# A change to a kernel

A Trainium2 kernel in raw Bass. Each change is traced through the code before it is run; then its result is given, and at the end why.

## The inputs

From the reference program:

~~~python
D_MODEL = 1024
BATCH = 1
SEQ = 256
DEPTH = 2
DEC_BATCH = 8
DEC_SEQ = 4
PAST_LEN = 1024
PAGE_SIZE = 128
HEAD_DIM = 64
LRU_WIDTH = D_MODEL // 2
LRU_BLOCKS = 8
LRU_BLOCK_W = LRU_WIDTH // LRU_BLOCKS
LRU_C = 8.0
CONV_W = 4
SWA_HEADS = (D_MODEL // 2) // HEAD_DIM
SWA_KV_HEADS = 2
SWA_GROUP = SWA_HEADS // SWA_KV_HEADS
SWA_WINDOW = 128
EVEN_MIX = LRU_WIDTH + SWA_HEADS * HEAD_DIM
DIL_WINDOWS = (128, 512, 2048)
DIL_RATES = (1, 4, 16)
N_DIL = 3
DIL_HEADS = 8
ODD_IN = N_DIL * 3 * DIL_HEADS * HEAD_DIM
ODD_MIX = DIL_HEADS * HEAD_DIM
BAND_BLOCK = 128
N_EXPERTS = 64
N_EXPERT_GROUPS = 8
TOPK_GROUPS = 4
TOP_K = 8
D_EXPERT = 256
D_SHARED = 256
ROUTED_SCALE = 2.5
MOE_BLOCK = 128
LN_EPS = 1e-5
DEEPNORM_ALPHA = (2 * DEPTH) ** 0.25
DEEPNORM_BETA = (8 * DEPTH) ** -0.25
N_EVEN = (DEPTH + 1) // 2
N_ODD = DEPTH // 2
kernel_name = 'hybrid_lru_swa_dilated_moe_step'
F32 = jnp.float32
~~~

The reference program's inputs, by name, type and shape:

~~~text
x_prompt: float32 [1, 256, 1024]
x_sample: float32 [8, 4, 1024]
state_lru_h: float32 [1, 8, 512]
state_lru_conv: float32 [1, 8, 3, 512]
cache_swa_kv: float32 [1, 8, 128, 2, 2, 64]
cache_dil1_kv: float32 [1, 8, 128, 2, 8, 64]
cache_dil2_kv: float32 [1, 8, 512, 2, 8, 64]
cache_dil3_kv: float32 [1, 8, 1024, 2, 8, 64]
w_in_even: float32 [1, 1024, 1792]
conv_w: float32 [1, 4, 512]
conv_b: float32 [1, 512]
w_rgate: float32 [1, 8, 64, 64]
b_rgate: float32 [1, 512]
w_igate: float32 [1, 8, 64, 64]
b_igate: float32 [1, 512]
lru_lambda: float32 [1, 512]
swa_sinks: float32 [1, 8]
w_out_even: float32 [1, 1024, 1024]
w_in_odd: float32 [1, 1024, 4608]
w_out_odd: float32 [1, 512, 1024]
ln1_g: float32 [2, 1024]
ln1_b: float32 [2, 1024]
ln2_g: float32 [2, 1024]
ln2_b: float32 [2, 1024]
w_router: float32 [2, 1024, 64]
router_bias: float32 [2, 64]
w_exp_gate: float32 [2, 64, 1024, 256]
w_exp_up: float32 [2, 64, 1024, 256]
w_exp_down: float32 [2, 64, 256, 1024]
w_sh_gate: float32 [2, 1024, 256]
w_sh_up: float32 [2, 1024, 256]
w_sh_down: float32 [2, 256, 1024]
~~~

## The kernel

This version passes the check below. Parts that the changes do not touch are left out, as marked.

~~~python
from contextlib import ExitStack
import numpy as np
import concourse.bass as bass
from concourse import mybir
F32 = mybir.dt.float32
I32 = mybir.dt.int32
BF16 = mybir.dt.bfloat16
ALU = mybir.AluOpType
ACT = mybir.ActivationFunctionType
AX = mybir.AxisListType
P = 128
D = 1024
NC = D // P
NPR, NSA = 256, 32
NT = NPR + NSA
NTP = 3 * P
NB, TS = 8, 4
ROWS = (P, P, NSA)
HD = 64
NH = 8
# ... lines 21 to 26 left out
BANK = 512
# ... lines 28 to 34 left out
SEQ_S = CONVW - 1 + TS
# ... lines 36 to 80 left out
    before = (g8[None, :] < g8[:, None]).astype(np.float32).reshape(1, 64)
# ... lines 82 to 96 left out
class Chain:
    def __init__(self, eng, sem):
        self.eng, self.sem, self.n = eng, sem, 0
    def __call__(self, ins):
        self.n += 1
        ins.then_inc(self.sem, 1)
        self.eng.wait_ge(self.sem, self.n)
def slope8(h):
    return -8.0 * 2.0 ** -(h + 1)
def build(nc, a, o):
    ctx = ExitStack()
    with ctx:
        def sb(name, shape, dt=F32):
            return ctx.enter_context(nc.sbuf_tensor(name, shape, dt))
        def sem(name):
            return ctx.enter_context(nc.semaphore(name))
        def per_layer(name):
            return [sem(f"{name}_{layer}") for layer in range(2)]
        ps = ctx.enter_context(nc.psum_tensor("ps", [P, 8, BANK], F32))
        ring = sb("ring", [P, RING, SLOT])
        x_tok = sb("x_tok", [P, 3, D])
        xT = sb("xT", [P, NC, NTP])
# ... lines 119 to 123 left out
        ident, tri, ones = (square[:, i * P:(i + 1) * P] for i in range(3))
# ... lines 125 to 128 left out
        before = misc[:, iota0 + PASSES * CAP:iota0 + PASSES * CAP + 64]
        row_slope = misc[:, iota0 + PASSES * CAP + 64:iota0 + PASSES * CAP + 65]
        row_head = misc[:, MISC - NH:MISC]
        arena = sb("arena", [P, 16900])
# ... lines 133 to 152 left out
        OD, _ = cut([("qk", (2, 3, 4 * NT)), ("v", (3, 3, 512)), ("work", (5380,))])
# ... lines 154 to 156 left out
        MO, _ = cut([("x_rest2", (D,)), ("xg", (NC, P)), ("yb", (3, D // 2)), ("y_rest", (D,)),
# ... lines 158 to 165 left out
        def logits_prepare(v):
            v.memset(MO["lgt"][:, NT:NTP], 0.0).then_inc(s_pad, 1)
            v.tensor_tensor(two_eyes, ident[:, 0:NE], ident[:, NE:2 * NE], ALU.add).then_inc(s_pad, 1)
# ... lines 169 to 172 left out
        yb = MO["yb"].rearrange("p k n -> p (k n)").bitcast(BF16).rearrange("p (k n) -> p k n", k=3)
        pgt = MO["pgt"].rearrange("p q n -> p (q n)").bitcast(BF16).rearrange("p (q n) -> p q n", q=2)
# ... lines 175 to 195 left out
        def wait_slot(eng, layer, m):
            eng.wait_ge(s_ring[layer][slot_of(m)], loaded(layer, m))
            return ring[:, slot_of(m), :]
        def free_slot(ins, layer, m):
# ... lines 200 to 247 stand in the diff
        def first_part(act, L, t):
# ... lines 249 to 264 stand in the diff
                if turn < 3:
# ... lines 266 to 285 stand in the diff
                nonlocal n
                n += 1
                ins.then_inc(s_ln, 1)
                if wait:
# ... lines 290 to 321 stand in the diff
                gain(1)
# ... lines 323 to 339 stand in the diff
        s_wg0 = sem("s_wg0")
        s_wg = sem("s_wg")
        s_arg = sem("s_arg")
# ... lines 343 to 352 left out
        s_so_copied = sem("s_so_copied")
# ... lines 354 to 371 left out
        def ev_tile_pe(pe, k, chunks=range(NC)):
# ... lines 373 to 383 left out
            if NC - 1 in chunks:
                ins.then_inc(s_ep, 1)
                if k % 6 == 5 or k == 13:
                    pe.wait_ge(s_ep, k + 1)
                    pe.sem_inc(s_free[0][slot_of(m)], 1)
# ... lines 389 to 392 left out
        def ev_tile_act(act, k):
            act.wait_ge(s_ep, k + 1)
            src = ps[:, 4 + k % 2, 0:NT]
# ... lines 396 to 399 left out
            act.activation(dst, src, ACT.Copy).then_inc(s_ep_copied[0], 1)
        lru = {}
        def ev_prepare_dve(v):
# ... lines 403 to 413 left out
            v.sem_inc(s_xr, 1)
# ... lines 415 to 429 left out
            v.sem_inc(s_xr, 1)
        def ev_lru_dve(v):
            ch, st = lru["chain"], EV["st"]
            xr, xc = EV["xr"], EV["xc"]
            def conv(j):
# ... lines 435 to 438 left out
                v.tensor_copy(samp[:, :, CONVW - 1:SEQ_S],
                              ps[:, 4 + k % 2, NPR:NT].rearrange("p (b s) -> p b s", s=TS)).then_inc(s_ep_copied[1], 1)
# ... lines 441 to 446 left out
                v.sem_inc(s_conv, 1)
            def scan_input(j):
# ... lines 449 to 453 left out
                v.sem_inc(s_arg, 1)
            def scan(j):
# ... lines 456 to 458 left out
                first = slice(SAMP0 - 1, SAMP0 - 1 + SEQ_S * (NB - 1) + 1, SEQ_S)
# ... lines 460 to 462 left out
            def gated(j):
# ... lines 464 to 471 left out
                last = SAMP0 + (NB - 1) * SEQ_S
                ch(v.tensor_tensor(dst[:, NB - 1], xc[:, j, last:last + TS], g3[:, NB - 1], ALU.mult))
                v.sem_inc(s_aout, 1)
# ... lines 475 to 498 left out
        def ev_gates_act(act):
            st = EV["st"]
            for n in range(8):
# ... lines 502 to 504 left out
                act.activation(dst[:, j, :], ps[:, 4 + n % 2, 0:CW], ACT.Sigmoid,
                               bias=st[:, j, 37 + n % 2:38 + n % 2]).then_inc(s_gate_act, 1)
# ... lines 507 to 630 left out
        def prompt_dve(v, c, between={}):
# ... lines 632 to 634 left out
            def finish(qb):
# ... lines 636 to 646 left out
                if L == 0:
                    scale = scale.rearrange("p (s i) -> p i s", s=2)
                    dst = c.osb.rearrange("p (i s d) -> p i s d", i=4, s=2)
                    src = ps[:, 6, :].rearrange("p (i s d) -> p i s d", i=4, s=2)
                    scale = scale.unsqueeze(3).broadcast_to([P, 4, 2, HD])
                else:
                    dst = c.osb.rearrange("p (h d) -> p h d", h=NH)
                    src = ps[:, 6, :].rearrange("p (h d) -> p h d", h=NH)
# ... lines 655 to 678 left out
        def prompt_act(act, c, between={}):
# ... lines 680 to 686 left out
            def copy(n):
                w = c.width(n // NH)
                act.wait_ge(s_pt, 16 * L + n + 1)
                if n >= 2:
                    act.wait_ge(s_pv, 16 * L + n - 1)
                act.activation(c.pt[:, n % 2, 0:w], ps[:, 3, 0:w], ACT.Copy).then_inc(s_ptc, 1)
# ... lines 693 to 697 left out
            def turned(qb):
                act.wait_ge(s_ot, 2 * L + qb + 1)
                tile0 = 4 if L == 0 else 0
                act.activation(mixT[:, tile0:tile0 + 4, qb * P:(qb + 1) * P],
                               ps[:, 7, :].rearrange("p (i t) -> p i t", i=4), ACT.Copy).then_inc(s_otc, 1)
# ... lines 703 to 718 left out
        def ev_dec_qz(eng_copy, v):
# ... lines 720 to 723 left out
            src = EV["q"][:, :, NPR:NT].rearrange("p i (b t) -> p i b t", t=TS)
# ... lines 725 to 728 left out
            v.sem_inc(s_qz, 1)
# ... lines 730 to 784 left out
        def ev_dec_dve(v, conv, scan_input):
# ... lines 786 to 811 left out
            def outputs():
                v.wait_ge(s_od, 1)
                src = ps[:, 7, 0:256].rearrange("p (b h t) -> p b h t", h=NH, t=TS)
                for s in range(2):
                    rows = slice(HD * s, HD * s + HD)
                    for i in range(4):
                        dst = mixT[rows, 4 + i, NPR:NT].rearrange("p (b t) -> p b t", t=TS)
                        v.tensor_copy(dst, src[rows, :, 4 * s + i, :]).then_inc(s_mix[0], 1)
# ... lines 820 to 827 left out
        def ev_dec_act(act):
            def exps():
                act.wait_ge(s_sd_dve, 8)
                for g in range(2):
                    act.activation(EV["sd"][:, g, :], EV["sd"][:, g, :], ACT.Exp, bias=dec_col(g, 2), scale=SCALE,
                                   accum_out=dec_col(g, 3)).then_inc(s_sd_exp, 1)
                    act.activation(dec_col(g, 4), EV["sink"][:, 24:25], ACT.Exp, bias=dec_col(g, 2)).then_inc(s_sd_exp, 1)
            def turned():
                act.wait_ge(s_ptd, 1)
                for g in range(2):
                    act.activation(EV["ptd"][:, g, 0:P], ps[:, 7, 2 * g * P:(2 * g + 1) * P],
                                   ACT.Copy).then_inc(s_ptd_copied, 1)
                    act.activation(EV["ptd"][0:NSA, g, P:2 * P], ps[0:NSA, 7, (2 * g + 1) * P:(2 * g + 2) * P],
                                   ACT.Copy).then_inc(s_ptd_copied, 1)
# ... lines 842 to 850 left out
            return {5: exps, 8: turned, 9: lambda: ev_tile_act(act, 10), 11: gates, 12: decay_and(0),
                    13: decay_and(1, 12), 14: decay_and(2), 15: decay_and(3, 13)}
        def out_proj_pe(pe):
            w = [wait_slot(pe, 0, 3), wait_slot(pe, 0, 4)]
            def tokens(t, tiles):
                for hf in range(2):
                    for j in tiles:
                        if j < 4:
# ... lines 859 to 865 stand in the diff
                        at = j * BANK + 256 * (d % 2)
                        ins = pe.matmul(ps[32 * d:32 * d + 32, ACC_SAMPLES, 0:256], mixT[:, j, 2 * P:NT],
                                        w[d // 2][:, at:at + 256], start=j == 4, stop=j == 3)
                return ins
            pe.wait_ge(*copied_value(12))
            tokens(0, range(4, 8))
# ... lines 872 to 881 stand in the diff
        s_lg = sem("s_lg")
        s_sc = sem("s_sc")
# ... lines 884 to 889 stand in the diff
        s_sh = sem("s_sh")
        s_sy = sem("s_sy")
        s_xb = sem("s_xb")
        s_rest = sem("s_rest")
        s_pm = per_layer("s_pm")
        s_ga = per_layer("s_ga")
        s_pgt = per_layer("s_pgt")
        s_pgtc = per_layer("s_pgtc")
        s_xg = per_layer("s_xg")
# ... lines 899 to 901 left out
        s_ht = per_layer("s_ht")
        s_htc = per_layer("s_htc")
        s_dn = per_layer("s_dn")
# ... lines 905 to 910 stand in the diff
            pe.wait_ge(s_tp_copied[0], 3 * (2 * L + 2))
            pe.wait_ge(s_tp_copied[1], 3 * (2 * L + 2))
            pe.wait_ge(s_wr, 32 * (L + 1))
            for c in range(NC // 2):
                for s in range(2):
                    ins = pe.matmul(ps[NE * s:NE * s + NE, 3, 0:NT], MO["wr"][:, NC // 2 * s + c, :],
                                    xT[:, NC // 2 * s + c, 0:NT], start=c == 0, stop=c == NC // 2 - 1)
# ... lines 918 to 935 left out
        def moe_shared_pe(pe, L):
            w = wait_slot(pe, L, SHARED[L])
            wg, wu = (w[:, i * 2048:(i + 1) * 2048].rearrange("p (c n) -> p c n", c=NC) for i in range(2))
# ... lines 939 to 952 left out
        def moe_shared_down_pe(pe, L):
            w = wait_slot(pe, L, SHARED[L])
            wd = w[:, 4096:6144].rearrange("p (j n) -> p j n", j=2)
            def tokens(t, parts=range(2)):
                for j in parts:
                    for hf in range(2):
                        pe.matmul(ps[:, 2 * t + hf, :], MO["sh"][:, j, t * P:(t + 1) * P],
                                  wd[:, j, hf * BANK:(hf + 1) * BANK], start=j == 0, stop=False)
# ... lines 961 to 966 left out
            pe.wait_ge(s_disp, L + 1)
# ... lines 968 to 973 left out
            pe.sem_inc(s_free[L][slot_of(SHARED[L])], 1)
        route_chain = {}
        def moe_route_dve(v, L):
# ... lines 977 to 1011 left out
            v.sem_inc(s_sel, 1)
# ... lines 1013 to 1028 left out
        def moe_pos_dve(v, L):
# ... lines 1030 to 1032 left out
            ch(v.scalar_tensor_tensor(out=pos, in0=ps[:, 2, 0:3 * NE].rearrange("p (t e) -> p t e", t=3), scalar=1.0,
                                      in1=sel, op0=ALU.add, op1=ALU.mult))
            ch(v.tensor_scalar(pos, pos, -1.0, None, ALU.add))
            for part in range(1, 3):
# ... lines 1037 to 1042 stand in the diff
            ch(v.tensor_scalar(sm[:, 7:8], sm[:, 7:8], float(NE // 4), float(NE // 4 - 1), ALU.mult, ALU.add))
            ch(v.tensor_copy(n_iter[:, :], sm[:, 7:8]))
            v.sem_inc(s_disp, 1)
        def moe_shared_dve(v, L, j):
                v.wait_ge(s_sact, 2 * L + j + 1)
                v.wait_ge(s_sgu, 4 * L + 2 * j + 2)
                v.tensor_tensor(MO["sh"][:, j, :], MO["shg"][:, j, :], ps[:, 6 + j, 0:NT], ALU.mult).then_inc(s_sh, 1)
        def part_at(t, part):
            return 3 * t + part if t < 2 else 6 + part
# ... lines 1052 to 1058 stand in the diff
            first_part(act, L, 2)
            act.wait_ge(s_lg, 2 * L + 2)
            act.activation(MO["scores"], ps[:, 2, 0:3 * NE].rearrange("p (t e) -> p t e", t=3),
                           ACT.Sigmoid).then_inc(s_sc, 1)
            for t in range(3):
                rows = slice(0, ROWS[t])
                act.wait_ge(s_rest, 6 * L + t + 1)
                act.activation(xb[rows, part_at(t, 1)], x_rest[t][rows], ACT.Copy).then_inc(s_xb, 1)
            act.activation(xb[NSA:2 * NSA, 6], x_rest[2][0:NSA], ACT.Copy).then_inc(s_xb, 1)
            for j in range(2):
                act.wait_ge(s_sgu, 4 * L + 2 * j + 1)
                act.activation(MO["shg"][:, j, :], ps[:, 4 + j, 0:NT], ACT.Silu).then_inc(s_sact, 1)
            for t in range(3):
                act.wait_ge(s_rest, 6 * L + 3 + t + 1)
                out, rows = (xb[:, 3 * t + 2], P) if t < 2 else (xb[2 * NSA:3 * NSA, 6], NSA)
                act.activation(out, x_rest[t][0:rows], ACT.Copy).then_inc(s_xb, 1)
        def moe_rest_dve(v, L, part):
            for t in range(3):
                rows = slice(0, ROWS[t])
                v.wait_ge(s_xb, 10 * L + (t + 1, (4, 5, 7)[t])[part])
                src = by_chunk(x_rest[t][rows]) if part else x_tok[rows, t, :].rearrange("t (f c) -> t c f", c=NC)
# ... lines 1080 to 1092 stand in the diff
                    pool.tensor_copy(slots, misc[:, bass.ds(iota0 + (i // 16) * CAP, CAP)]).then_inc(s_pm[L], 1)
                    pool.tensor_copy(pos, MO["pos"][:, :, bass.ds(e, 2)]).then_inc(s_pm[L], 1)
                    pool.tensor_copy(turn_b[:, q, :, P:P + 6].rearrange("p t (k u) -> p t k u", u=2),
                                     gparts[:, :, :, bass.ds(e, 2)]).then_inc(s_pm[L], 1)
                    pool.wait_ge(s_pm[L], 6 * n + 4)
                    pool.sem_inc(s_pm[L], 1)
                    for t in range(3):
                        for u in range(2):
                            ins = pool.tensor_scalar(pm[:, q, t, u * CAP:(u + 1) * CAP], slots, pos[:, t, u:u + 1], None,
# ... lines 1102 to 1107 stand in the diff
                for k in range(7):
                    m = 3 * NSA if k == 6 else P
                    lhs = xb[0:m, k, c * P:(c + 1) * P]
                    ins = pe.matmul(ps[:, TOK_A + hf, (c % 4) * P:(c % 4 + 1) * P], lhs, pm[0:m, q, k // 3, :],
                                    start=k == 0, stop=k == 6)
            ins.then_inc(s_ga[L], 1)
        def turn_pe(pe, L, n, q):
            at = 0
            for t in range(3):
                m = ROWS[t]
                w = m + 6
                ins = pe.matmul(ps[:, WORK, at:at + w], pm[0:m, q, t, :], turn_b[0:m, q, t, P - m:P + 6],
                                start=True, stop=True)
# ... lines 1121 to 1132 stand in the diff
                                    start=c == 0, stop=c == NC - 1)
            ins.then_inc(s_gu[L], 1)
        def hidden_pe(pe, L, n):
            pe.wait_ge(s_h2[L], n + 1)
            for j in range(2):
                ins = pe.transpose(ps[:, WORK, j * P:(j + 1) * P], MO["h"][:, j * P:(j + 1) * P], ident)
            ins.then_inc(s_ht[L], 1)
        def down_pe(pe, L, n, q, it, last=False):
            pe.wait_ge(s_ring_dn[L][q], (it + 1) * 32)
            for hf in range(2):
                if not last:
                    pe.wait_ge(s_xg[L], 2 * (n + 1) + hf + 1)
                for j in range(2):
                    for u in range(2):
                        w = ring[:, slot_of(EXP0[L] + 2 * q + u), 4096:6144].rearrange("p (j n) -> p j n", j=2)
# ... lines 1148 to 1173 stand in the diff
            with eng.Fori(0, more) as i:
                step(2 * i + 1, 1, i)
                step(2 * i + 2, 0, i + 1)
            step(2 * more + 1, 1, more)
            last(2 * more + 1, 1, more)
            return more
        def moe_pairs_pe(pe, L):
# ... lines 1181 to 1188 stand in the diff
                hidden_pe(pe, L, n - 1)
                gather_pe(pe, L, n, q, 1)
                pe.wait_ge(s_htc[L], n)
                turn_pe(pe, L, n, q)
                down_pe(pe, L, n - 1, 1 - q, it if q else it - 1)
                up_pe(pe, L, n, q, it)
                scatter_pe(pe, L, n - 1, 1 - q)
            def last(n, q, it):
# ... lines 1197 to 1204 stand in the diff
            def tokens(n, hf):
                act.wait_ge(s_ga[L], 2 * n + hf + 1)
                act.activation(MO["xg"][:, 4 * hf:4 * hf + 4, :], ps[:, TOK_A + hf, :].rearrange("p (c s) -> p c s", c=4),
                               ACT.Copy).then_inc(s_xg[L], 1)
            def hidden(n):
                act.wait_ge(s_ht[L], n + 1)
                act.activation(MO["hT"], ps[:, WORK, 0:2 * P].rearrange("p (j s) -> p j s", j=2),
                               ACT.Copy).then_inc(s_htc[L], 1)
            def parts(n):
                for hf in range(2):
                    act.wait_ge(s_dn[L], 2 * n + hf + 1)
                    act.activation(yb[:, 0, hf * BANK:(hf + 1) * BANK], ps[:, TOK_A + hf, :],
                                   ACT.Copy).then_inc(s_yb[L], 1)
                for hf in range(2):
                    act.wait_ge(s_yc[L], 4 * n + hf + 1)
                    half = slice(hf * BANK, (hf + 1) * BANK)
                    act.activation(yb[:, 1, half], MO["y_rest"][:, half], ACT.Copy).then_inc(s_yb[L], 1)
            def silu(n):
                act.wait_ge(s_gu[L], n + 1)
                act.activation(MO["sg"], ps[:, WORK, 0:DE], ACT.Silu).then_inc(s_si[L], 1)
            def first(n, q, it):
                tokens(n, 0)
                tokens(n, 1)
                silu(n)
            def step(n, q, it):
                tokens(n, 0)
                hidden(n - 1)
                tokens(n, 1)
                parts(n - 1)
# ... lines 1234 to 1240 stand in the diff
            def turned(n, q):
                v.wait_ge(s_pgt[L], n + 3)
                v.tensor_copy(pgt[:, q, 0:2 * P].rearrange("p (t m) -> p t m", t=2),
                              ps[:, WORK, 0:2 * (P + 6)].rearrange("p (t m) -> p t m", t=2)[:, :, 0:P])
                v.tensor_copy(pgt[:, q, 2 * P:NT], ps[:, WORK, 2 * (P + 6):2 * (P + 6) + NSA]).then_inc(s_pgtc[L], 1)
                v.tensor_copy(MO["gsum"][:, 0:12].rearrange("p (t g) -> p t g", t=2),
                              ps[:, WORK, 0:2 * (P + 6)].rearrange("p (t m) -> p t m", t=2)[:, :, P:P + 6])
                v.tensor_copy(MO["gsum"][:, 12:18], ps[:, WORK, 2 * (P + 6) + NSA:2 * (P + 6) + NSA + 6]).then_inc(
                    s_pgtc[L], 1)
                v.wait_ge(s_pgtc[L], 2 * n + 2)
                for u in range(2):
                    rows = slice(64 * u, 64 * u + 64)
                    v.tensor_reduce(MO["own_gate"][rows, q:q + 1],
                                    MO["gsum"].rearrange("p (k u) -> p u k", u=2)[rows, u, :], AX.X,
                                    ALU.add).then_inc(s_own[L], 1)
            def outputs(n):
                for hf in range(2):
                    half = slice(hf * BANK, (hf + 1) * BANK)
                    v.wait_ge(s_yb[L], 4 * n + hf + 1)
                    v.tensor_tensor(MO["y_rest"][:, half], ps[:, TOK_A + hf, :], yb[:, 0, half],
                                    ALU.subtract).then_inc(s_yc[L], 1)
                for hf in range(2):
                    half = slice(hf * BANK, (hf + 1) * BANK)
                    v.wait_ge(s_yb[L], 4 * n + hf + 3)
                    v.tensor_tensor(yb[:, 2, half], MO["y_rest"][:, half], yb[:, 1, half],
                                    ALU.subtract).then_inc(s_yc[L], 1)
            def hidden(n, q):
                v.wait_ge(s_own[L], 2 * n + 2)
                v.wait_ge(s_si[L], n + 1)
                v.scalar_tensor_tensor(out=MO["h"], in0=MO["sg"], scalar=MO["own_gate"][:, q:q + 1],
                                       in1=ps[:, WORK, DE:2 * DE], op0=ALU.mult, op1=ALU.mult).then_inc(s_h2[L], 1)
            def first(n, q, it):
                turned(n, q)
                hidden(n, q)
            def step(n, q, it):
                turned(n, q)
# ... lines 1277 to 1283 stand in the diff
        s_kst = [sem("s_kst_0"), sem("s_kst_1")]
        s_dp = sem("s_dp")
        s_w1 = sem("s_w1")
# ... lines 1287 to 1307 left out
        xflat = xT[:, :, :].rearrange("p c t -> p (c t)")
# ... lines 1309 to 1345 left out
        def item_copied(eng, n):
            eng.wait_ge(s_op_copied[n % 2], n // 2 + 1)
# ... lines 1348 to 1350 left out
        def od_stage_pe(pe):
# ... lines 1352 to 1363 left out
            pe.wait_ge(s_tp_copied[0], 9)
            pe.wait_ge(s_tp_copied[1], 9)
            for n, (kind, a_, b_) in enumerate(OD_ITEMS):
                if n >= 2:
                    item_copied(pe, n - 2)
                bank = 2 + n % 2
                if kind == "qk":
                    m = (0, 3, 4, 5)[a_]
                    w = wait_slot(pe, 1, m).rearrange("p (c n) -> p c n", c=NC)
# ... lines 1373 to 1375 left out
                elif kind == "v" and a_ < 8:
                    quarter, t = divmod(a_, 2)
                    w = wait_slot(pe, 1, 1 + quarter // 2).rearrange("p (c n) -> p c n", c=NC)
# ... lines 1379 to 1399 left out
                for last, slots in ((("qk", 0, 5), (0,)), (("v", 8, 0), (1, 2)), (("qk", 1, 5), (3,)),
                                    (("qk", 2, 5), (4,)), (("qk", 3, 5), (5,))):
                    if (kind, a_, b_) == last:
                        pe.wait_ge(s_op, n + 1)
                        for m in slots:
                            pe.sem_inc(s_free[1][slot_of(m)], 1)
# ... lines 1406 to 1416 left out
        def od_items_copy(eng, copy, parity, start, pause):
            for n, (kind, a_, b_) in enumerate(OD_ITEMS):
                if n % 2 == parity:
                    bank = 2 + n % 2
                    eng.wait_ge(s_op, n + 1)
# ... lines 1422 to 1450 left out
        def od_stage_dve(v):
            statistics, normalise = odd_prompt_dve(v)
# ... lines 1453 to 1463 left out
        def od_stage_act(act):
            exps, copy, turned = odd_prompt_act(act)
# ... lines 1466 to 1524 left out
        def odd_prompt_dve(v):
            def statistics(n):
                _, qb, s = unit(n)
                h = 2 * unit(n)[0] + s
                w = 3 * P * (qb + 1)
                v.wait_ge(s_s, 16 + n + 1)
                if n >= 2:
                    v.wait_ge(s_pt, 16 + n - 1)
                v.scalar_tensor_tensor(out=p_s[:, n % 2, 0:w], in0=p_dist[qb], scalar=slope8(h), in1=unit_scores(n),
                                       op0=ALU.mult, op1=ALU.add).then_inc(s_sp, 1)
                v.wait_ge(s_sp, 16 + n + 1)
                v.tensor_reduce(mx1[:, n:n + 1], p_s[:, n % 2, 0:w], AX.X, ALU.max).then_inc(s_mx, 1)
                v.wait_ge(s_mx, 16 + n + 1)
                v.tensor_scalar(nb1[:, n:n + 1], mx1[:, n:n + 1], -SCALE, None, ALU.mult).then_inc(s_nb, 1)
# ... lines 1539 to 1550 left out
        def odd_prompt_act(act):
# ... lines 1552 to 1556 left out
            def copy(n):
                w = 3 * P * (unit(n)[1] + 1)
                act.wait_ge(s_pt, 16 + n + 1)
                if n >= 2:
                    act.wait_ge(s_pv, 16 + n - 1)
                act.activation(p_pt[:, n % 2, 0:w], unit_scores(n), ACT.Copy).then_inc(s_ptc, 1)
            def turned(block):
                i, qb = divmod(block, 2)
                act.wait_ge(s_ot, 2 + block + 1)
                act.activation(mixT[:, i, qb * P:(qb + 1) * P], ps[:, 6 + block % 2, P:2 * P], ACT.Copy).then_inc(s_otc, 1)
            return exps, copy, turned
        def od_dec_prepare(pool):
# ... lines 1569 to 1574 left out
            for g in range(3):
                for i in range(4):
                    src = OD["q"][:, g, i, NPR:NT].rearrange("p (b t) -> p b t", t=TS)
                    for s in range(2):
                        rows = slice(HD * s, HD * s + HD)
                        pool.tensor_copy(q8[rows, g, i, 2 * i + s], src[rows]).then_inc(s_qz1, 1)
            pool.wait_ge(s_qz1, 25)
            pool.tensor_copy(kns, OD["k"][:, :, :, NPR:NT]).then_inc(s_qz1, 1)
# ... lines 1583 to 1601 left out
        def od_dec_pe(pe):
            turn = lambda g, ck: od_dec_turn(pe, g, ck)
            for g in range(2):
                def scores(ck):
# ... lines 1606 to 1609 left out
                    bank, col, gg = (0, ck * P, 1) if ck < 4 else (1, (ck - 4) * P, 0 if ck == 4 else 2)
# ... lines 1611 to 1639 left out
                for ck in range(7):
                    ins = pe.transpose(flat[:, ck * P:(ck + 1) * P], s1[:, ck * P:(ck + 1) * P], ident)
                    if ck == 3:
                        ins.then_inc(s_p1, 1)
                pe.transpose(flat[0:3 * NSA, 7 * P:8 * P], s1[:, OLD:OLD + 3 * NSA], ident).then_inc(s_p1, 1)
# ... lines 1645 to 1654 left out
                pe.matmul(ps[:, 7, :], pt1[0:3 * NSA, 7, :], own_v, start=False, stop=True).then_inc(s_o1, 1)
                pe.wait_ge(s_o1, g + 1)
                for bb in range(4):
                    pe.sem_inc(s_free[1][slot_of(6 + 4 * g + bb)], 1)
            od_out_pe(pe, 0, range(3))
            outputs_t(pe, 1)
            wait_slot(pe, 1, 14)
            od_out_pe(pe, 0, (3,)).then_inc(s_f, 1)
# ... lines 1663 to 1669 stand in the diff
            for j in blocks:
                w = w_out[j] if j < 3 else ring[:, slot_of(14), 0:D]
                for x in range(2):
                    ins = pe.matmul(ps[0:rows, 2 * t + x, :], mixT[:, j, t * P:t * P + rows],
                                    w[:, x * BANK:(x + 1) * BANK], start=j == 0, stop=j == 3)
            return ins
        def od_samples_pe(pe):
            for j in range(4):
                w = w_out[j] if j < 3 else ring[:, slot_of(14), 0:D]
                for d in range(4):
                    ins = pe.matmul(ps[32 * d:32 * d + 32, ACC_SAMPLES, 0:256], mixT[:, j, 2 * P:NT],
                                    w[:, 256 * d:256 * d + 256], start=j == 0, stop=j == 3)
            return ins
        def outputs_t(pe, g):
            pe.wait_ge(s_sm1, 8 * g + 8)
            pe.transpose(ps[:, 4, 0:P], o_twice, ident).then_inc(s_ot1, 1)
        def od_dec_keys(eng, copy, parity, g, ck):
            if g == 0 and ck == 0:
                eng.wait_ge(s_qz1, 26)
                eng.wait_ge(s_s, 32)
            for bb in range(parity, 4, 2):
                n = 28 * g + 4 * ck + bb
                eng.wait_ge(s_kt, n + 1)
                if g or ck >= 2:
                    eng.wait_ge(s_sd1, 8 * g + max(ck - 1, 0))
                copy(kt1[:, ck % 2, bb], ps[:, 2 + n % 2, :].rearrange("p (i n) -> p i n", i=4)).then_inc(
                    s_kt_copied[parity], 1)
        def od_dec_dve(v):
            def outputs_copy(g):
                v.wait_ge(s_ot1, g + 1)
                for s in range(2):
                    rows = slice(HD * s, HD * s + HD)
                    dst = mixT[rows, 0:4, NPR + 16 * g:NPR + 16 * g + 16].rearrange("p i (b t) -> p i b t", t=TS)
                    src = ps[rows, 4, 0:P].rearrange("p (b i s t) -> p s i b t", b=4, i=4, s=2)[:, s]
                    v.tensor_copy(dst, src).then_inc(s_mix[1], 1)
# ... lines 1705 to 1736 left out
        def od_dec_act(act):
            copy = lambda dst, src: act.activation(dst, src, ACT.Copy)
            for g in range(2):
# ... lines 1740 to 1745 left out
                act.activation(s1, s1, ACT.Exp, bias=c(1), scale=SCALE, accum_out=c(2)).then_inc(s_ex1, 1)
# ... lines 1747 to 1750 left out
                act.activation(pt1[:, 0:4, :], flat[:, 0:4 * P].rearrange("p (k r) -> p k r", k=4),
                               ACT.Copy).then_inc(s_p1c, 1)
                act.wait_ge(s_p1, 2 * g + 2)
                act.activation(pt1[:, 4:7, :], flat[:, 4 * P:7 * P].rearrange("p (k r) -> p k r", k=3),
                               ACT.Copy).then_inc(s_p1c, 1)
                act.activation(pt1[0:3 * NSA, 7, :], flat[0:3 * NSA, 7 * P:8 * P], ACT.Copy).then_inc(s_p1c, 1)
# ... lines 1757 to 1767 left out
        def _(sp):
            def load(layer, m, parts):
# ... lines 1770 to 1772 left out
                for dst, src in parts:
                    sp.dma_start(dst, src).then_inc(s_ring[layer][slot_of(m)], 16)
            def shift(kind, rows):
                name, w = (("swa", P), ("dil1", WIN[0]), ("dil2", WIN[1]), ("dil3", WIN[2]))[kind]
                dst, src = o[f"{name}_kv_sample"], a[f"cache_{name}_kv"]
                for b in rows:
                    sp.dma_start(dst[0, b, 0:w - TS].rearrange("k a h d -> k (a h d)"),
                                 src[0, b, TS:w].rearrange("k a h d -> k (a h d)")).then_inc(s_copy, 16)
# ... lines 1781 to 1790 left out
            def expert(L, i, u, first=False):
# ... lines 1792 to 1799 left out
                for dst, src in (gate, up):
                    sp.dma_start(dst, src).then_inc(s_ring[L][s], 16)
                downs.append(down)
                if u % 2:
                    if not first:
                        sp.wait_ge(s_dn[L], 2 * (2 * i - 1 + q))
                    while downs:
                        dst, src = downs.pop(0)
                        sp.dma_start(dst, src).then_inc(s_ring_dn[L][q], 16)
# ... lines 1809 to 1854 left out
            def out_even(hf):
# ... lines 1856 to 1859 left out
                parts = [(dst[:, 0:4, :], w[0:512, cols].rearrange("(j p) n -> p j n", p=P))]
# ... lines 1861 to 1894 left out
            for b in range(4):
                d2 = a["cache_dil2_kv"][0, b].rearrange("(k p) a h d -> p k (a h d)", p=P)
                parts = [(ring[:, slot_of(6 + b), 0:4 * D].rearrange("p (k n) -> p k n", k=4), d2)]
# ... lines 1898 to 1995 left out
        def _(act):
# ... lines 1997 to 2002 left out
            copy = lambda dst, src: act.activation(dst, src, ACT.Copy)
# ... lines 2004 to 2111 left out
~~~

## The check

Each version is built for the chip and then run in the instruction-level simulator with its race detector on. The run must end, and the outputs must be finite and agree with the reference within bounds. A version can fail by a data race, a semaphore race, a deadlock, NaN or inf, wrong values, a read of memory that it has not written, or a refusal by the build. The simulator fills memory that was never written with NaN and refuses most reads of bytes that still belong to an earlier tile. The race detector takes semaphore waits and drains, with what follows from them, as order. Queue order serves between TensorE's matmuls and transposes, except in the row-tile case below; on another engine it does not order a compute instruction's write after an earlier compute instruction's read, whatever the distance. It also counts as data races, when nothing orders them, two engines on one PSUM bank and 32-partition quadrant, reads included; two matmuls from different row tiles of one tiling mode into one bank and quadrant; and two Pool instructions in which different Q7 cores both read or both write the same 16 partitions, the cores being counted from each operand's start partition. A wait on an engine's compute instruction covers its earlier compute instructions. Most reads of SBUF or PSUM bytes last written under another tensor's name are refused, padding included.

## Change 1, to the kernel above

~~~diff
--- before.py
+++ after.py
@@ -200,48 +200,62 @@
             ins.then_inc(s_free[layer][slot_of(m)], 1)
         s_tp = sem("s_tp")
         s_tp_copied = [sem("s_tp_copied_act"), sem("s_tp_copied_dve")]
-        IDLE = {0: (6, (3, 15, 13)), 1: (7, (15, 12, 5)), 2: (6, (3, 15, 13))}
+        IDLE = {0: (7, (0, 0, 9)), 1: (7, (15, 12, 5)), 2: (7, (8, 13, 6))}
+        LN_ORDER = ((0, 2, 1), (0, 1, 2), (0, 1, 2), (0, 1, 2))
+        def norm_order(turn):
+            return LN_ORDER[turn - 1] if turn else (0, 1, 2)
         def keep_busy(pe, bank, n):
             for _ in range(n):
                 pe.matmul(ps[:, bank, 0:P], ident, ident, start=True, stop=True)
+        def turned_block(turn, t, hf):
+            if t == 2 and turn:
+                return ps[:, 5 + hf, 0:P].rearrange("p (c t) -> p c t", t=NSA)
+            return ps[:, hf, :].rearrange("p (c t) -> p c t", t=P)[:, :, 0:ROWS[t]]
         def xt_pe(pe, turn):
-            for t in range(3):
+            for place, t in enumerate(norm_order(turn)):
                 if turn == 0:
                     pe.wait_ge(s_x, 16 * 3)
                 else:
                     bank, counts = IDLE[turn - 1]
-                    keep_busy(pe, bank, counts[t])
+                    if turn == 1:
+                        pe.wait_ge(s_so_copied, 1)
+                    keep_busy(pe, bank, counts[place])
                     wait_residual(pe, turn - 1, t)
                 for hf in range(2):
-                    n = turn * 3 + t
-                    if n:
+                    n = turn * 3 + place
+                    if n and (t < 2 or turn == 0):
                         pe.wait_ge(s_tp_copied[hf], n)
                     for j in range(4):
                         c = 4 * hf + j
                         src = x_tok[0:ROWS[t], t, :].rearrange("t (p c) -> t c p", c=NC)[:, c, :]
-                        ins = pe.transpose(ps[:, hf, j * P:j * P + ROWS[t]], src, ident[0:ROWS[t], 0:ROWS[t]])
+                        ins = pe.transpose(turned_block(turn, t, hf)[:, j, :], src, ident[0:ROWS[t], 0:ROWS[t]])
                     ins.then_inc(s_tp, 1)
         def xt_copy(eng, copy, turn, hf, blocks=range(3)):
             for t in blocks:
-                eng.wait_ge(s_tp, 2 * (turn * 3 + t) + hf + 1)
+                eng.wait_ge(s_tp, 2 * (turn * 3 + norm_order(turn).index(t)) + hf + 1)
                 m = ROWS[t]
-                src = ps[:, hf, :].rearrange("p (c t) -> p c t", t=P)[:, :, 0:m]
-                copy(xT[:, 4 * hf:4 * hf + 4, t * P:t * P + m], src).then_inc(s_tp_copied[hf], 1)
+                copy(xT[:, 4 * hf:4 * hf + 4, t * P:t * P + m], turned_block(turn, t, hf)).then_inc(s_tp_copied[hf], 1)
         ACC_SAMPLES, TOK_A, TOK_B, WORK = 4, 5, 6, 7
         s_f = sem("s_f")
         s_fsamp = sem("s_fsamp")
         s_ln = sem("s_ln")
         s_gb = sem("s_gb")
         s_rt_ln = sem("s_rt_ln")
-        LN_S, LN_R, LN_B, LN_ALL = ((3, 9, 15), (3, 7, 13)), ((5, 11, 17), (8, 14, 17)), ((6, 12, 18), (9, 15, 18)), 18
+        LN_S = ((3, 15, 9), (3, 7, 13), (3, 7, 13), (3, 7, 13))
+        LN_B = ((6, 18, 13), (9, 15, 18), (9, 15, 18), (9, 15, 18))
+        LN_ALL = 18
+        def ready(turn, t, hf=1):
+            if turn == 0:
+                return (1, 3 + hf, 2)[t]
+            return 4 + 3 * (turn - 1) + t + 1
         LN_ALL_ACT = 6
         SUM0, SUM1, MINUS_MEAN, SQUARES, ROOT, RSTD, OFFSET, EPS_COL = range(8)
         def col(t, k):
             return stats[0:ROWS[t], t, k:k + 1]
         def wait_residual(eng, turn, t):
-            eng.wait_ge(s_ln, LN_ALL * turn + LN_B[turn % 2][t])
+            eng.wait_ge(s_ln, LN_ALL * turn + LN_B[turn][t])
         def samples_act(act, turn):
-            act.wait_ge(s_f, 3 * turn + 3)
+            act.wait_ge(s_f, ready(turn, 2))
             for j in range(4):
                 act.activation(f_samp[0:NSA, 256 * j:256 * j + 256], ps[32 * j:32 * j + 32, 4, 0:256],
                                ACT.Copy).then_inc(s_fsamp, 1)
@@ -249,16 +263,17 @@
             rows = slice(0, ROWS[t])
             if t == 0:
                 act.wait_ge(s_sout, (OUT0, OUT1)[L])
+            wait_residual(act, 2 * L, t)
             act.activation(by_chunk(xb[rows, part_at(t, 0)]), x_tok[rows, t, :].rearrange("t (f c) -> t c f", c=NC),
                            ACT.Copy).then_inc(s_xb, 1)
         def ln_act(act, turn):
             act.activation(col(0, ROOT), col(0, EPS_COL), ACT.Sqrt)
             def root(t):
-                act.wait_ge(s_ln, LN_ALL * turn + LN_S[turn % 2][t])
+                act.wait_ge(s_ln, LN_ALL * turn + LN_S[turn][t])
                 m = ROWS[t]
                 act.activation(ln_scratch[0:m], x_tok[0:m, t, :], ACT.Square, bias=col(t, MINUS_MEAN),
                                accum_out=col(t, SQUARES)).then_inc(s_rt_ln, 1)
-                act.wait_ge(s_rt_ln, LN_ALL_ACT * turn + 2 * t + 1)
+                act.wait_ge(s_rt_ln, LN_ALL_ACT * turn + 2 * LN_ORDER[turn].index(t) + 1)
                 act.activation(col(t, ROOT), col(t, SQUARES), ACT.Sqrt, bias=col(t, EPS_COL),
                                scale=1 / D).then_inc(s_rt_ln, 1)
             def turned(t):
@@ -266,20 +281,20 @@
                     for hf in range(2):
                         xt_copy(act, lambda dst, src: act.activation(dst, src, ACT.Copy), turn + 1, hf, (t,))
             root(0)
-            if turn % 2:
-                samples_act(act, turn)
+            samples_act(act, turn)
+            if turn:
                 root(1)
                 turned(0)
                 root(2)
                 turned(1)
+                turned(2)
             else:
+                first_part(act, 0, 0)
+                root(2)
                 root(1)
-                samples_act(act, turn)
                 turned(0)
+                turned(2)
                 turned(1)
-                root(2)
-                first_part(act, turn // 2, 0)
-            turned(2)
         def ln_dve(v, turn):
             n = LN_ALL * turn
             def done(ins, wait=True):
@@ -290,32 +305,34 @@
                     v.wait_ge(s_ln, n)
             def centred(t):
                 return ps[0:ROWS[t], 2 * t:2 * t + 2, :].rearrange("p b n -> p (b n)")
-            def statistics(t):
+            def statistics(t, halves=range(2)):
                 m = ROWS[t]
                 z = x_tok[0:m, t, :]
-                v.wait_ge(s_f, 3 * turn + t + 1)
                 if t == 2:
                     v.wait_ge(s_fsamp, 4 * (turn + 1))
-                for hf in range(2):
+                for hf in halves:
+                    v.wait_ge(s_f, ready(turn, t, hf))
                     f, x = ps[0:m, 2 * t + hf, :], z[:, hf * BANK:(hf + 1) * BANK]
                     if t == 2:
                         f = f_samp[0:m, hf * BANK:(hf + 1) * BANK]
                     done(v.scalar_tensor_tensor(out=x, in0=x, scalar=ALPHA, in1=f, op0=ALU.mult, op1=ALU.add,
                                                 accum_out=col(t, SUM0 + hf)), hf)
+                if 1 not in halves:
+                    return
                 done(v.tensor_scalar(col(t, MINUS_MEAN), col(t, SUM0), col(t, SUM1), -1 / D, ALU.add, ALU.mult))
             def gain(t):
                 v.wait_ge(s_gb, 32 * (turn + 1))
                 done(v.scalar_tensor_tensor(out=centred(t), in0=x_tok[0:ROWS[t], t, :], scalar=col(t, MINUS_MEAN),
                                             in1=gb[0:ROWS[t], 0, :], op0=ALU.add, op1=ALU.mult), False)
             def root(t):
-                v.wait_ge(s_rt_ln, LN_ALL_ACT * turn + 2 * t + 2)
+                v.wait_ge(s_rt_ln, LN_ALL_ACT * turn + 2 * LN_ORDER[turn].index(t) + 2)
                 done(v.reciprocal(col(t, RSTD), col(t, ROOT)))
             def bias(t):
                 done(v.scalar_tensor_tensor(out=x_tok[0:ROWS[t], t, :], in0=centred(t), scalar=col(t, RSTD),
                                             in1=gb[0:ROWS[t], 1, :], op0=ALU.mult, op1=ALU.add), False)
             statistics(0)
             gain(0)
-            if turn % 2:
+            if turn:
                 statistics(1)
                 root(0)
                 bias(0)
@@ -323,17 +340,21 @@
                 statistics(2)
                 root(1)
                 bias(1)
+                gain(2)
+                root(2)
+                bias(2)
             else:
                 root(0)
                 bias(0)
-                statistics(1)
+                statistics(2)
+                statistics(1, (0,))
+                gain(2)
+                root(2)
+                bias(2)
+                statistics(1, (1,))
                 gain(1)
                 root(1)
                 bias(1)
-                statistics(2)
-            gain(2)
-            root(2)
-            bias(2)
         s_ep = sem("s_ep")
         s_ep_copied = [sem("s_ep_copied_act"), sem("s_ep_copied_dve")]
         s_ev_par = sem("s_ev_par")
@@ -859,7 +880,8 @@
                             pe.wait_ge(s_aout, j + 1)
                         ins = pe.matmul(ps[:, 2 * t + hf, :], mixT[:, j, t * P:(t + 1) * P],
                                         w[hf][:, j * BANK:(j + 1) * BANK], start=j == 4, stop=j == 3)
-                return ins
+                    if 0 in tiles and (t or hf):
+                        ins.then_inc(s_f, 1)
             def samples(tiles):
                 for j in tiles:
                     for d in range(4):
@@ -872,10 +894,10 @@
             tokens(1, range(4, 8))
             samples(range(4, 8))
             ev_states_pe(pe)
-            tokens(0, range(4)).then_inc(s_f, 1)
-            tokens(1, range(4)).then_inc(s_f, 1)
+            tokens(0, range(4))
             samples(range(4)).then_inc(s_f, 1)
-            pe.wait_ge(s_f, 3)
+            tokens(1, range(4))
+            pe.wait_ge(s_f, 4)
             for m in (3, 4):
                 pe.sem_inc(s_free[0][slot_of(m)], 1)
         s_wr = sem("s_wr")
@@ -884,6 +906,7 @@
         s_rt = per_layer("s_rt")
         s_sel = sem("s_sel")
         s_ps = sem("s_ps")
+        s_pos = sem("s_pos")
         s_disp = sem("s_disp")
         s_sgu = sem("s_sgu")
         s_sact = sem("s_sact")
@@ -905,6 +928,8 @@
         s_yb = per_layer("s_yb")
         s_yc = per_layer("s_yc")
         s_own = per_layer("s_own")
+        s_plast = sem("s_plast")
+        pgt_last = MO["wr"].rearrange("p c e -> p (c e)")[:, 0:NT]
         def iterations(eng):
             return eng.value_load(n_iter[0:1, 0:1], min_val=NE // 4 - 1, max_val=PASSES * NE // 4 - 1)
         def moe_route_pe(pe, L):
@@ -1037,6 +1062,7 @@
                 v.tensor_copy(pos[NSA * part:NSA * (part + 1), 2, :], pos[0:NSA, 2, :]).then_inc(s_rt[L], 1)
                 ch.n += 1
             v.wait_ge(s_rt[L], ch.n)
+            v.sem_inc(s_pos, 1)
             ch(v.tensor_reduce(sm[:, 6:7], ps[:, 2, 3 * NE:4 * NE], AX.X, ALU.max))
             ch(v.tensor_scalar(sm[:, 8:8 + PASSES], thresholds, sm[:, 6:7], None, ALU.is_lt))
             ch(v.tensor_reduce(sm[:, 7:8], sm[:, 8:8 + PASSES], AX.X, ALU.add))
@@ -1052,7 +1078,8 @@
         def by_chunk(v):
             return v.rearrange("t (c f) -> t c f", c=NC)
         def moe_act_head(act, L):
-            first_part(act, L, 1)
+            for t in range(L ^ 1, 2):
+                first_part(act, L, t)
             act.activation(col(0, OFFSET), col(0, EPS_COL), ACT.Sigmoid)
             act.wait_ge(s_lg, 2 * L + 1)
             act.activation(MO["lgt"][:, 0:NT], ps[:, 3, 0:NT], ACT.Copy).then_inc(s_sc, 1)
@@ -1080,13 +1107,15 @@
                 v.tensor_tensor(by_chunk(x_rest[t][rows]), src, by_chunk(xb[rows, part_at(t, part)]),
                                 ALU.subtract).then_inc(s_rest, 1)
         def moe_pairs_pool(pool, L):
-            pool.wait_ge(s_disp, L + 1)
+            pool.wait_ge(s_pos, L + 1)
             pool.sem_inc(s_pgt[L], 2)
             cur = MO["cur"]
-            with pool.Fori(0, iterations(pool) + 1) as i:
+            def slots_of(i, first=False):
                 for q in range(2):
                     n = 2 * i + q
                     pool.wait_ge(s_pgt[L], n + 1)
+                    if not first:
+                        pool.wait_ge(s_ga[L], 2 * n - 2)
                     pool.sem_inc(s_pm[L], 1)
                     e = (i % 16) * 4 + 2 * q
                     slots, pos = cur[:, q, 0:CAP], cur[:, q, CAP:CAP + 6].rearrange("p (t u) -> p t u", u=2)
@@ -1102,6 +1131,10 @@
                                                      ALU.is_equal)
                     ins.then_inc(s_pm[L], 1)
                     pool.wait_ge(s_pm[L], 6 * n + 6)
+            slots_of(0, True)
+            pool.wait_ge(s_disp, L + 1)
+            with pool.Fori(1, iterations(pool) + 1) as i:
+                slots_of(i)
         def gather_pe(pe, L, n, q, hf):
             pe.wait_ge(s_pm[L], 6 * n + 6)
             for c in range(4 * hf, 4 * hf + 4):
@@ -1121,12 +1154,14 @@
                 at += w
             ins.then_inc(s_pgt[L], 1)
         def up_pe(pe, L, n, q, it):
-            pe.wait_ge(s_xg[L], 2 * n + 2)
+            pe.wait_ge(s_xg[L], 2 * n + 1)
             pe.wait_ge(s_pgtc[L], 2 * n + 2)
             for u in range(2):
                 s = slot_of(EXP0[L] + 2 * q + u)
                 pe.wait_ge(s_ring[L][s], static_dma[L][s] + (it + 1) * 32)
             for c in range(NC):
+                if c == NC // 2:
+                    pe.wait_ge(s_xg[L], 2 * n + 2)
                 for u in range(2):
                     w = ring[:, slot_of(EXP0[L] + 2 * q + u), 0:4096].rearrange("p (g c n) -> p c g n", g=2, c=NC)
                     ins = pe.matmul(ps[64 * u:64 * u + CAP, WORK, :], MO["xg"][:, c, u * CAP:(u + 1) * CAP], w[:, c],
@@ -1148,26 +1183,32 @@
                         ins = pe.matmul(ps[64 * u:64 * u + CAP, TOK_A + hf, :], MO["hT"][:, j, 64 * u:64 * u + CAP],
                                         w[:, j, hf * BANK:(hf + 1) * BANK], start=j == 0, stop=j == 1)
                 ins.then_inc(s_dn[L], 1)
-        def scatter_pe(pe, L, n, q, last=False):
+        def scatter_pe(pe, L, n, q):
             def samples():
                 for part in range(3):
                     for d in range(4):
-                        ins = pe.matmul(ps[32 * d:32 * d + 32, ACC_SAMPLES, 0:256], pgt[:, q, 2 * P:NT],
-                                        yb[:, part, 256 * d:256 * d + 256], start=False, stop=last and part == 2)
-                return ins
+                        pe.matmul(ps[32 * d:32 * d + 32, ACC_SAMPLES, 0:256], pgt[:, q, 2 * P:NT],
+                                        yb[:, part, 256 * d:256 * d + 256], start=False, stop=False)
             pe.wait_ge(s_yc[L], 4 * n + 4)
-            if not last:
-                samples()
+            samples()
             for t in range(2):
                 for part in range(3):
                     for hf in range(2):
-                        ins = pe.matmul(ps[:, 2 * t + hf, :], pgt[:, q, t * P:(t + 1) * P],
+                        pe.matmul(ps[:, 2 * t + hf, :], pgt[:, q, t * P:(t + 1) * P],
                                         yb[:, part, hf * BANK:(hf + 1) * BANK], start=False,
-                                        stop=last and part == 2)
-                if last:
-                    ins.then_inc(s_f, 1)
-            if last:
-                samples().then_inc(s_f, 1)
+                                        stop=False)
+        def scatter_last_pe(pe, L, n, q):
+            pe.wait_ge(s_plast, L + 1)
+            for t in range(2):
+                for hf in range(2):
+                    pe.wait_ge(s_yb[L], 4 * n + hf + 1)
+                    ins = pe.matmul(ps[:, 2 * t + hf, :], pgt_last[:, t * P:(t + 1) * P],
+                                    MO["y_rest"][:, hf * BANK:(hf + 1) * BANK], start=False, stop=True)
+                ins.then_inc(s_f, 1)
+            for d in range(4):
+                ins = pe.matmul(ps[32 * d:32 * d + 32, ACC_SAMPLES, 0:256], pgt_last[:, 2 * P:NT],
+                                MO["y_rest"][:, 256 * d:256 * d + 256], start=False, stop=True)
+            ins.then_inc(s_f, 1)
         def over_pairs(eng, L, first, step, last):
             more = iterations(eng)
             first(0, 0, 0)
@@ -1181,8 +1222,8 @@
             pe.wait_ge(s_xb, 10 * (L + 1))
             def first(n, q, it):
                 gather_pe(pe, L, n, q, 0)
+                turn_pe(pe, L, n, q)
                 gather_pe(pe, L, n, q, 1)
-                turn_pe(pe, L, n, q)
                 up_pe(pe, L, n, q, it)
             def step(n, q, it):
                 gather_pe(pe, L, n, q, 0)
@@ -1197,8 +1238,7 @@
                 hidden_pe(pe, L, n)
                 pe.wait_ge(s_htc[L], n + 1)
                 down_pe(pe, L, n, q, it, True)
-                keep_busy(pe, WORK, 11)
-                scatter_pe(pe, L, n, q, True)
+                scatter_last_pe(pe, L, n, q)
             over_pairs(pe, L, first, step, last)
         def moe_pairs_act(act, L):
             act.wait_ge(s_disp, L + 1)
@@ -1234,7 +1274,10 @@
                 silu(n)
             def last(n, q, it):
                 hidden(n)
-                parts(n)
+                for hf in range(2):
+                    act.wait_ge(s_dn[L], 2 * n + hf + 1)
+                    act.activation(MO["y_rest"][:, hf * BANK:(hf + 1) * BANK], ps[:, TOK_A + hf, :],
+                                   ACT.Copy).then_inc(s_yb[L], 1)
             over_pairs(act, L, first, step, last)
         def moe_pairs_dve(v, L):
             v.wait_ge(s_disp, L + 1)
@@ -1277,7 +1320,7 @@
                 outputs(n - 1)
                 hidden(n, q)
             def last(n, q, it):
-                outputs(n)
+                v.tensor_copy(pgt_last, pgt[:, q, :]).then_inc(s_plast, 1)
             over_pairs(v, L, first, step, last)
         s_op = sem("s_op")
         s_op_copied = [sem("s_op_copied_act"), sem("s_op_copied_dve")]
@@ -1663,7 +1706,7 @@
             od_out_pe(pe, 1, (3,)).then_inc(s_f, 1)
             pe.wait_ge(s_mix[1], 4)
             od_samples_pe(pe).then_inc(s_f, 1)
-            pe.wait_ge(s_f, 6 + 3)
+            pe.wait_ge(s_f, ready(2, 2))
             pe.sem_inc(s_free[1][slot_of(14)], 1)
         def od_out_pe(pe, t, blocks):
             rows = ROWS[t]
~~~

### Trace

1. Hunks in order.
 - `IDLE`, `LN_ORDER`, `turned_block`, `xt_pe`, `xt_copy`: idle bank 7; sample block turned in banks 5 and 6; first norm's block order 0, 2, 1.
 - `LN_S`, `LN_B`, `ready`: new thresholds for `s_ln` and `s_f`.
 - `samples_act`, `first_part`: new waits.
 - `ln_act`, `ln_dve`: order changed, `statistics` can run by halves.
 - `out_proj_pe`: four `s_f` increments instead of three.
 - `s_pos`, `s_plast`, `pgt_last` (in `MO["wr"]`): new.
 - `moe_act_head`: block 0 of layer 1 moves here.
 - `moe_pairs_pool`: first trip peeled, waits `s_pos`, adds an `s_ga` wait.
 - `up_pe`: `s_xg` wait split.
 - `scatter_pe` loses its last case; `scatter_last_pe` is added, from fp32 `y_rest` and `pgt_last`.
 - `first` (PE) and the three `last` functions; `od_dec_pe`'s `s_f` wait.

2. `s_f` in turn 0. `if 0 in tiles and (t or hf)` skips only t=0, hf=0. So block 0 gives 1, samples 2, block 1 gives 3 and 4. `ready(0, …)` is `(1, 3 + hf, 2)[t]`, which agrees. Turn 1 expects 5, 6, 7: `scatter_last_pe` increments after t=0, t=1 and the samples. Turn 2 expects 8, 9, 10, the odd stage's three increments, and its wait is `ready(2, 2)` = 4+3+3 = 10. Turn 3 expects 11 to 13. Counts hold.

3. `s_ln` in turn 0, by hand: statistics(0) 1-3, gain 4, root 5, bias 6; statistics(2) 7-9; half of statistics(1) 10; gain(2) 11, root 12, bias 13; other half 14, mean 15; gain 16, root 17, bias 18. `LN_S[0]` = (3, 15, 9) and `LN_B[0]` = (6, 18, 13) match. For later turns: 3; gain 4; 7; root 8; bias 9; gain(1) 10; 13; root 14; bias 15; 16, 17, 18. Those match (3, 7, 13) and (9, 15, 18).

4. Is a `SUM0` of block 1 read before it lands? Count 10 carries no wait of its own, but `root(2)` waits 12 and the second half waits 14, then the mean reads it. The Trainium skill's VectorE page warns that same-engine read-after-write needs a semaphore; these waits supply it.

5. `s_rt_ln` in turn 0. Block 2 has index 1: ACT waits 3 and reaches 4, and DVE waits 2*1+2 = 4. Block 1 gives 5 and 6. ACT runs root(0), samples_act, first_part, root(2), root(1); DVE needs exactly that order. `first_part` waits count 6, which DVE reaches with root(0) alone. No cycle appears in the printed lines; the producer behind `s_sout` is left out.

6. Transposes in turn 1. Place 0 waits `s_tp_copied` ≥ 3, place 1 (t=2) has no such wait, place 2 waits 5. ACT copies 0, 2, 1, so 5 means blocks 0 and 2 are out. `xt_copy` for t=2 waits 2*(3+1)+hf+1 = 9 or 10, the increments of place 1. Turns 2 and 3 use natural order, with 6 and 7, then 9 and 10.

7. Can the missing wait let t=2 write banks 5 and 6 under a reader? `centred(2)` is banks 4 and 5, rows 0-31, but `wait_residual` follows bias(2). The last MoE readers of 5 and 6 are ACT copies raising `s_yb`, which PE awaits. After the block is copied, `moe_route_pe` waits 6 on both counters for L=0 and 12 for L=1, and `od_stage_pe` waits 9, before their matmuls. The shape is 4×32 = 128 columns, as sliced. This closes.

8. PSUM conflicts in turn 0. When DVE reads bank 2 at `s_f` 3, PE writes bank 3. gain(2) writes banks 4 and 5 after `s_fsamp` 4, so ACT has left bank 4; PE is in 2 and 3, later 0 and 1. Idle matmuls in bank 7 run after `s_so_copied`; who raises that is left out. In turn 3 bank 7 held the odd decode output; `outputs_t` waits `s_sm1` ≥ 16 before the projection's end, and its producers are left out as well.

9. `first_part` now runs at `s_f` ≥ 2 while PE still reads `mixT` for block 1. Could `xb` overlay `mixT`? `OD` is 6912+4608+5380 = 16900 words, the whole arena, and `mixT` is live beside it; an overlay with `xb` in MO is therefore not indicated. Residual 0 is awaited by the new line. `s_xb` stays in order: L=0 has block 0 in the norm and then 1 and 2; L=1 has `range(0, 2)` and then 2. DVE's 1, 2, 3, then 4, 5, 7 still fit.

10. Pool. `s_pos` comes after DVE's wait on the chain and pos copies, so `pos` has landed. `gparts`' writer is left out; anything DVE wrote earlier is covered by the awaited chain. `slots_of(0)` does n=0 and 1 with `s_pgt` primed to 2. For i=1, n=2: `s_pgt` ≥ 3 is turn 0, and `s_ga` ≥ 2 is both halves of gather 0; n=3 needs `s_ga` 4. PE's `first` turns before gathering half 1, and this wait protects `pm[0]`. For the last n, `2 * n - 2` names the gather of n-2, always issued before. `n_iter` is loaded only after `s_disp`, and trips 1..iterations plus the peeled one equal the old count.

11. `up_pe`. Chunks 0-3 come from `tokens(n, 0)`, awaited by 2n+1; chunk 4 waits 2n+2. Bank 7 is free through `s_pgtc`. In `first`, turn before gather half 1 uses bank 7, already separate from 6, and `gather_pe` half 0 awaited `pm`.

12. The last pair. ACT writes `y_rest` after `s_dn` 2n+1; PE issued that down after `scatter_pe(n-1)` had waited `s_yc` 4n, so DVE's reads of `y_rest` are over. `s_yb` enters at 4n and goes to 4n+1 and 4n+2, exactly what `scatter_last_pe` waits. The down overwrites TOK_A after `s_xg` 2n+2 and the same `s_yc`.

13. `pgt_last`: `wr` has 8×64 = 512 fp32 columns, 288 used. DVE copies `pgt[:, q]` with q=1, awaited in `turned` by `s_pgtc` 2n+2. The old `wr` reader, routing, ended before `s_pgt`. PE waits `s_plast` L+1. Both matmul operands are fp32, 512 moving columns at most, `start=False` onto the open sums. Could an early odd-stage load land on `wr`'s bytes? Those SP lines are left out, so no fault follows. Precision rises, since the split into bf16 parts is replaced by fp32.

14. Later turns. `samples_act` moves ahead of root(1) in turn 2 and waits `s_f` 10; PE reaches that from odd-stage copies that precede the norm, so no printed loop is formed. In turn 1 it waits 7, which needs only the last scatter.

15. All recomputed counts and orders agree. The riskiest new access is the fp32 read of `pgt_last` in reused `wr` bytes, closed by `pe.wait_ge(s_plast, L + 1)`; next is Pool's rewrite of `pm` in the trips after the peeled one, closed by `pool.wait_ge(s_ga[L], 2 * n - 2)`. What remains is overlay and load order in lines left out. The forecast is a pass.

Verdict before the run: it passes the check (chance of passing: 76 in 100).

### Result

The version passed the check. It also gave the right result on a Trainium2 chip.

## Why change 1 passed

A near version failed with a data race:

~~~text
RaceCondition: Single-core race (core 0)
WRITE(arena) without proper synchronization with prior op READ(arena) which is PE instruction #494, but this WRITE is only synchronized with PE instructions through #470.
Prior Instruction I-4054 :  PE Matmult out=[dt.float32@ps_set+3456:[[4096, 128], [1, 128]]] in=[dt.bfloat16@arena_set+19560:[[33800, 128], [1, 128]], dt.bfloat16@arena_set+12160:[[33800, 128], [1, 128]]] start_tensor_calc=False stop_tensor_calc=False tile_size=(128, 128) tile_position=(0, 0) 
[cut]
~~~

From that version to this one:

~~~diff
--- before.py
+++ after.py
@@ -1111,8 +1111,10 @@
             pool.sem_inc(s_pgt[L], 2)
             cur = MO["cur"]
-            def slots_of(i):
+            def slots_of(i, first=False):
                 for q in range(2):
                     n = 2 * i + q
                     pool.wait_ge(s_pgt[L], n + 1)
+                    if not first:
+                        pool.wait_ge(s_ga[L], 2 * n - 2)
                     pool.sem_inc(s_pm[L], 1)
                     e = (i % 16) * 4 + 2 * q
@@ -1130,5 +1132,5 @@
                     ins.then_inc(s_pm[L], 1)
                     pool.wait_ge(s_pm[L], 6 * n + 6)
-            slots_of(0)
+            slots_of(0, True)
             pool.wait_ge(s_disp, L + 1)
             with pool.Fori(1, iterations(pool) + 1) as i:
~~~

The weak point is `pm`, which Pool rewrites two pairs later while PE gathers read it. In the new `first`, `turn_pe(pe, L, n, q)` precedes `gather_pe(pe, L, n, q, 1)`, so the turn's `s_pgt` increment no longer covers the second gather. For n=2, slot q=0 again, Pool needs `s_pgt` 3 (2 primed, 1 from turn 0). `pool.wait_ge(s_ga[L], 2 * n - 2)` then asks for 2, both gathers of pair 0.

The near version lacked that line. Its message names a PE matmul writing `ps` at 3456 = 6·512 + 384: bank `TOK_A + 1`, chunk 7, the second gather. Both operands are bf16 in the arena, which fits the gather's `xb` and `pm`, whose definitions are left out. If #470 is the last turn matmul, #494 is the 24th of 28 gather matmuls: chunk 7, k=2, the last read of `pm`'s block 0. The writer is not named; likely it is Pool's `tensor_scalar` for n=2.

In the kernel before the change, `first` turned after both gathers, so `s_pgt` covered them; `step` still does. The rule comes from the check and the message: a wait on an engine's compute instruction covers it and that engine's earlier compute instructions, not later ones.

The trace in hindsight. The forecast was right. Step 10 decided it: it saw that `first` turns before gathering half 1, computed `s_pgt` 3 and `s_ga` 2 for n=2, and named the wait that protects `pm`. The near run confirms this.



Steps 5, 8, 9, 10, 13 and 14 lean partly on left-out lines: the `s_sout` producer, the writer of `gparts`, who raises `s_so_copied` and `s_sm1`, where `xb` lies, `wr`'s shape and later loads, and the odd-stage copies. Of the earlier readers of banks 5 and 6, step 7 names only the norm's own `centred(2)` and the MoE copies. The pass settles these doubts for the simulated run. "Precision rises" in step 13 is a guess; no run shown measures it.

To carry over. When a signalling instruction is moved ahead of a reader of a reused buffer, check whether the buffer's next writer relied on that signal to cover the reader. If it did, look for a wait on the reader's own semaphore, counted for the first reuse of the slot.
